# A change to a kernel

A Trainium2 kernel in raw Bass. Each change is traced through the code before it is run; then its result is given, and at the end why.

## The inputs

From the reference program:

~~~python
D_MODEL = 1024
BATCH = 1
SEQ = 256
DEPTH = 1
CHUNK = 64
D_CONV = 3 * D_MODEL // 4
CONV_WIDTH = 31
D_SSM = D_MODEL // 4
SSM_GROUP = 16
N_SSM_GROUPS = D_SSM // SSM_GROUP
SSM_STATE = 64
D_IN = 2 * D_CONV + D_SSM + 2 * D_MODEL
N_EXPERTS = 32
TOP_K = 4
D_FF_EXPERT = D_MODEL
SWIGLU_LIMIT = 7.0
SWIGLU_ALPHA = 1.702
MOE_BLOCK = 256
NORM_EPS = 1e-6
kernel_name = "hybrid_conformer_s5_moe_block"
_drawn_inputs = setup_inputs
def setup_inputs(seed: int = 0) -> dict:
    key = jax.random.key(seed)
    ks = jax.random.split(key, 32)
    f32 = jnp.float32
    L, D, G, P, H = DEPTH, D_MODEL, N_SSM_GROUPS, SSM_STATE, SSM_GROUP
    E, F = N_EXPERTS, D_FF_EXPERT
    def nrm(k, shape, scale):
        return jax.random.normal(k, shape, f32) * scale
    log_step = jax.random.uniform(ks[9], (L, G), f32, math.log(1e-3), math.log(1e-1))
    a_re = -0.5 + nrm(ks[7], (L, G, P), 0.01)
    a_im = math.pi * jnp.arange(P, dtype=f32)[None, None, :] + nrm(ks[8], (L, G, P), 0.01)
    return {
        "x": nrm(ks[0], (BATCH, SEQ, D), 1.0),
        "norm_mix_g": 1.0 + nrm(ks[1], (L, D), 0.05),
        "w_in": nrm(ks[2], (L, D, D_IN), D ** -0.5),
        "conv_w": nrm(ks[3], (L, CONV_WIDTH, D_CONV), CONV_WIDTH ** -0.5),
        "conv_b": nrm(ks[4], (L, D_CONV), 0.02),
        "conv_ln_g": 1.0 + nrm(ks[5], (L, D_CONV), 0.05),
        "conv_ln_b": nrm(ks[6], (L, D_CONV), 0.02),
        "w_conv_out": nrm(ks[10], (L, D_CONV, D), D_CONV ** -0.5),
        "ssm_a_re": a_re,
        "ssm_a_im": a_im,
        "ssm_log_step": log_step,
        "ssm_b_re": nrm(ks[11], (L, G, P, H), (2 * H) ** -0.5),
        "ssm_b_im": nrm(ks[12], (L, G, P, H), (2 * H) ** -0.5),
        "ssm_c_re": nrm(ks[13], (L, G, H, P), (2 * P) ** -0.5),
        "ssm_c_im": nrm(ks[14], (L, G, H, P), (2 * P) ** -0.5),
        "ssm_d": nrm(ks[15], (L, D_SSM), 1.0),
        "w_ssm_glu": nrm(ks[16], (L, D_SSM, D_SSM), D_SSM ** -0.5),
        "b_ssm_glu": nrm(ks[17], (L, D_SSM), 0.02),
        "w_ssm_out": nrm(ks[18], (L, D_SSM, D), D_SSM ** -0.5),
        "w_out": nrm(ks[19], (L, D, D), D ** -0.5),
        "norm_ffn_g": 1.0 + nrm(ks[20], (L, D), 0.05),
        "w_router": nrm(ks[21], (L, D, E), D ** -0.5),
        "b_router": nrm(ks[22], (L, E), 0.01),
        "w_gate_up": nrm(ks[23], (L, E, D, 2 * F), D ** -0.5),
        "b_gate_up": nrm(ks[24], (L, E, 2 * F), 0.02),
        "w_down": nrm(ks[25], (L, E, F, D), F ** -0.5),
        "b_down": nrm(ks[26], (L, E, D), 0.02),
        "norm_final_g": 1.0 + nrm(ks[27], (D,), 0.05),
    }
def setup_inputs(seed=0):
    import zlib
    import numpy as np
    out = dict(_drawn_inputs(seed))
    spreads = {}
    factors = {'conv_ln_b': 2.916,
     'ssm_a_re': 64.0,
     'b_ssm_glu': 7.726,
     'b_gate_up': 5.38,
     'b_down': 6.171,
     'ssm_a_im': 2.75,
     'ssm_b_re': 4.07,
     'ssm_b_im': 5.884,
     'ssm_c_re': 3.614,
     'ssm_c_im': 3.244}
    for name, (base, spread) in spreads.items():
        noise = np.random.default_rng([zlib.crc32(name.encode()), seed]).standard_normal(out[name].shape)
        drawn = base * np.exp(spread * noise) if base else spread * noise
        out[name] = __import__('jax').numpy.asarray(drawn.astype(out[name].dtype))
    for name, factor in factors.items():
        out[name] = (out[name] * factor).astype(out[name].dtype)
    return out
~~~

## The kernel

This version passes the check below. Parts that the changes do not touch are left out, as marked.

~~~python
import numpy as np
import concourse.bass as bass
from concourse import mybir
from contextlib import ExitStack
F32 = mybir.dt.float32
BF16 = mybir.dt.bfloat16
I32 = mybir.dt.int32
U32 = mybir.dt.uint32
ALU = mybir.AluOpType
ACT = mybir.ActivationFunctionType
AX = mybir.AxisListType
D = 1024
T = 256
TT = T // 128
KD = D // 128
DC = 768
KC = DC // 128
W = 31
DS = 256
G, P, H = 16, 64, 16
ST = G * P // 128
E = 32
TOPK = 4
FF = 1024
CAP = 64
MORE = T // CAP - 1
EPS = 1e-6
CH = 2048
SLOTS = 24
PER = 12
NCH = 15
WRING = 6
ORDER = [3, 0, 4, 1, 6, 5, 2] + list(range(7, 15))
TWO_PI = 6.283185307179586
C1 = 6.28125
C2 = float(np.float32(np.round((TWO_PI - C1) * 2 ** 20) / 2 ** 20))
C3 = float(TWO_PI - C1 - C2)
ROUND = 12582912.0
SCAN_TAPS = 4
WARM = 4, 8
LEVELS = 8
BLOCK_STEPS = 15
AGAIN_STEPS = 6
MORE_STEPS = MORE * BLOCK_STEPS + AGAIN_STEPS
def build(nc, x, norm_mix_g, w_in, conv_w, conv_b, conv_ln_g, conv_ln_b, w_conv_out,
          ssm_a_re, ssm_a_im, ssm_log_step, ssm_b_re, ssm_b_im, ssm_c_re, ssm_c_im, ssm_d,
          w_ssm_glu, b_ssm_glu, w_ssm_out, w_out, norm_ffn_g, w_router, b_router,
          w_gate_up, b_gate_up, w_down, b_down, norm_final_g, out):
    with ExitStack() as ctx:
        def sb(name, shape, dt=F32):
            return ctx.enter_context(nc.sbuf_tensor(name, shape, dt))
        def sem(name):
            return ctx.enter_context(nc.semaphore(name))
        ring = sb("ring", [128, SLOTS * CH])
        def at(slot, n, off=0):
            return ring[:, slot * CH + off:slot * CH + off + n]
        def grid(ap, *dims):
            names = "abcd"[:len(dims)]
            sizes = {c: d for c, d in zip(names[1:], dims[1:])}
            return ap.rearrange(f"p ({' '.join(names)}) -> p {' '.join(names)}", **sizes)
        wconv = grid(at(6, 3 * CH), KC, D)
        wssm = grid(at(12, CH), 2, D)
        wout = grid(at(13, 4 * CH), KD, D)
        wglu = grid(at(22, 512, 1536), 2, DS)
        cosT, sinT = grid(at(9, CH), ST, T), grid(at(10, CH), ST, T)
        braw = grid(at(11, 512), 2, 2, 128)
        bu = [grid(at(11, 512, 512 * i), 2, T) for i in range(2)]
# ... lines 68 to 76 left out
        PADT = T + W - 1
        vT = grid(at(21, KC * PADT), KC, PADT)
        silu = grid(at(21, KC * T), KC, T)
        conv = grid(at(22, KC * T), KC, T)
# ... lines 81 to 83 left out
        NX = len(xs)
# ... lines 85 to 100 left out
        hT = grid(area[:, 0:2048], KD, T)
# ... lines 102 to 105 left out
        sig_a = grid(area[:, 3072:3584], 2, T)
# ... lines 107 to 111 left out
        ident = sb("ident", [128, 128])
# ... lines 113 to 124 left out
        par = late[:, 0:54]
        taps = grid(late[:, 54:54 + KC * W], KC, W)
        mag = late[:, 240:248]
        par_rows = ring[0:54, 12 * CH:12 * CH + 128]
        tap_rows = at(22, DC)[0:W, :]
        ssb = grid(at(12, 256, 128), 2, ST, H)
        bbar = grid(at(12, 256, 384), 2, ST, H)
        btmp = grid(at(12, 128, 640), ST, H)
        pw = grid(at(12, LEVELS * 2 * ST, 768), LEVELS, 2, ST)
        brow = ring[0:1, 19 * CH + 1984:19 * CH + 1984 + E]
        sm = sb("sm", [128, 12])
        cld = grid(at(22, 256, 1024), 2, 2, P)
        gmask = at(12, 8, 1000)
        gpairs = at(12, 4, 1008)
        pmask = grid(at(12, 4, 996), 2, 2)
        hmask = at(12, 2, 1016)
        bank = [ctx.enter_context(nc.psum_tensor(f"bank{i}", [128, 512], F32)) for i in range(8)]
        zz = grid(bank[4][:, :], 2, T)
        def win_bank(n):
            return bank[5 + n % 3]
        p_ls, p_g, p_cb, p_lg, p_lb = par[:, 0:8], par[:, 8:16], par[:, 16:22], par[:, 22:28], par[:, 28:34]
        p_d, p_bg, p_re, p_im = par[:, 34:36], par[:, 36:38], par[:, 38:46], par[:, 46:54]
        log_steps = ring[0:ST, 12 * CH + 1018:12 * CH + 1020]
        ss, rstd, ss4 = sm[:, 0:2], sm[:, 2:4], sm[:, 4:8]
        top_sum, neg_top = sm[:, 8:10], sm[:, 10:12]
        dt8, th, lrdt, kk, rr, ra, den, t1, t2, fr, fi, pool_tmp = (at(12, ST, 900 + ST * n) for n in range(12))
        x_in = [sem(f"x_in{t}") for t in range(TT)]
        par_in = sem("par_in")
        tap_in = sem("tap_in")
        ls_rows = sem("ls_rows")
        ssm_in = sem("ssm_in")
        c_in = sem("c_in")
        bias_in = sem("bias_in")
# ... lines 158 to 166 left out
        stored = sem("stored")
        dve_own = sem("dve_own")
        pool_own = sem("pool_own")
        consts = sem("consts")
        params_pe = sem("params_pe")
        params_sb = sem("params_sb")
        x_sq = sem("x_sq")
        var_x = sem("var_x")
# ... lines 175 to 181 left out
        dve_th = sem("dve_th")
        act_mag = sem("act_mag")
        dve_rr = sem("dve_rr")
        act_sin = sem("act_sin")
        dve_f = sem("dve_f")
        tables = sem("tables")
        raw_ready = sem("raw_ready")
        rawT_pe = sem("rawT_pe")
        rawT_sb = sem("rawT_sb")
        win_pe = sem("win_pe")
        win_act = sem("win_act")
        win_dve = sem("win_dve")
        bu_pe = sem("bu_pe")
        bu_sb = sem("bu_sb")
        turned = sem("turned")
        scanned = sem("scanned")
        states = sem("states")
        y_pe = sem("y_pe")
        y_pre = sem("y_pre")
        y_gelu = sem("y_gelu")
        glu_pe = sem("glu_pe")
        glu_sig = sem("glu_sig")
        y_glu = sem("y_glu")
        conv_done = sem("conv_done")
        mean_pe = sem("mean_pe")
        centred = sem("centred")
# ... lines 208 to 266 left out
        def _(sp):
            for t in range(TT):
                sp.dma_start(x_sb[:, t, :], x[0, t * 128:t * 128 + 128, :]).then_inc(x_in[t], 16)
            sp.dma_start(log_steps, ssm_log_step[0].rearrange("(t g) -> t g", g=2)).then_inc(par_in, 16)
            r0 = ST
            for src, n in ((norm_mix_g, 8), (conv_b, 6), (conv_ln_g, 6), (conv_ln_b, 6), (ssm_d, 2), (b_ssm_glu, 2)):
                sp.dma_start(par_rows[r0:r0 + n, :], src[0].rearrange("(k p) -> k p", p=128)).then_inc(par_in, 16)
                r0 += n
            for src in (ssm_a_re, ssm_a_im):
                sp.dma_start(par_rows[r0:r0 + ST, :], src[0].rearrange("(t g) p -> t (g p)", g=2)).then_inc(par_in, 16)
                r0 += ST
            def load_win(c):
                if c >= WRING:
                    sp.wait_ge(win_pe, c - WRING + 1)
                sp.dma_start(grid(at(c % WRING, CH), KD, 256),
                             win_v[:, :, ORDER[c] * 256:ORDER[c] * 256 + 256]).then_inc(win_in[c % WRING], 16)
            load_win(0)
            sp.dma_start(tap_rows, conv_w[0]).then_inc(tap_in, 16)
            for ri, src in enumerate((ssm_c_re, ssm_c_im)):
                sp.dma_start(cld[:, ri, :, :], src[0].rearrange("(c g) h p -> (g h) c p", c=2)).then_inc(c_in, 16)
            for ri, src in enumerate((ssm_b_re, ssm_b_im)):
                sp.dma_start(ssb[:, ri, :, :], src[0].rearrange("(t g) p h -> (g p) t h", g=2)).then_inc(ssm_in, 16)
            load_win(1)
            for n in range(3):
                sp.dma_start(bias32[32 * n:32 * n + 32, :], b_gate_up[0]).then_inc(bias_in, 16)
            for c in range(2, WRING):
                load_win(c)
            sp.dma_start(wglu, w_ssm_glu[0].rearrange("(k p) n -> p k n", p=128)).then_inc(glu_in, 16)
            for c in range(WRING, NCH):
                load_win(c)
            sp.dma_start(wconv, w_conv_out[0].rearrange("(k p) n -> p k n", p=128)).then_inc(wconv_in, 16)
            sp.wait_ge(tables, 1)
            sp.wait_ge(dve_f, 1)
            sp.dma_start(wssm, w_ssm_out[0].rearrange("(k p) n -> p k n", p=128)).then_inc(wssm_in, 16)
            def load(e, j, half):
                if j < KD:
                    src, dst = gu_v[e, :, j, :], at(half * PER + j, CH)
                else:
                    c = j - KD
                    src, dst = dn_v[e, c // 2, :, c % 2 * 2:c % 2 * 2 + 2, :], grid(at(half * PER + j, CH), 2, D)
                sp.dma_start(dst, src).then_inc(pair_in[(half * PER + j) // 2], 16)
            def load_pair(e, j, half):
                if j < KD:
                    src, dst = gu_v[e, :, j:j + 2, :], grid(at(half * PER + j, 2 * CH), 2, CH)
                else:
                    src, dst = dn_v[e, (j - KD) // 2], grid(at(half * PER + j, 2 * CH), 4, D)
                sp.dma_start(dst, src).then_inc(pair_in[(half * PER + j) // 2], 16)
            sp.wait_ge(y_pe, ST)
            sp.dma_start(gffn, norm_ffn_g.to_broadcast([128, D])).then_inc(ffn_in, 16)
            sp.dma_start(wrt, w_router[0].rearrange("(p k) n -> p k n", p=128)).then_inc(ffn_in, 16)
            sp.dma_start(brow, b_router).then_inc(ffn_in, 16)
            sp.dma_start(bdown, b_down[0]).then_inc(down_in, 16)
            sp.wait_ge(states, ST)
            load(1, 11, 1)
            load(0, 9, 0)
            load(0, 10, 0)
            def load_over_win(js):
                for j in js:
                    sp.wait_ge(win_pe, NCH - WRING + (j - (NCH - WRING)) % WRING + 1)
                    load(0, j, 0)
            load_over_win((3, 4, 5, 0))
            sp.wait_ge(biasb_ready, 1)
            sp.dma_start(wout, w_out[0].rearrange("(k p) n -> p k n", p=128)).then_inc(wout_in, 16)
            load_over_win((1, 2))
            sp.wait_ge(silu_ready, KC)
            load(1, 10, 1)
            sp.wait_ge(ssm_pe, 4)
# ... lines 334 to 371 left out
        def _(pool):
            own = [0]
            def link(ins):
                own[0] += 1
                ins.then_inc(pool_own, 1)
                pool.wait_ge(pool_own, own[0])
            g = nc.gpsimd
            link(g.memset(ident[:, :], 0.0))
            g.affine_select(out=ident[:, :], in_=ident[:, :], compare_op=ALU.not_equal, fill=1.0, base=0,
                            pattern=[[-1, 128]], channel_multiplier=1).then_inc(consts, 1)
            g.memset(ones_1, 1.0).then_inc(ones_ready, 1)
            pool.wait_ge(par_in, 16 * 9)
            g.tensor_copy(par_rows[0:ST, :].rearrange("t (g p) -> t g p", g=2),
                          log_steps.unsqueeze(2).to_broadcast([ST, 2, P])).then_inc(ls_rows, 1)
            g.memset(vT[:, :, 0:W - 1], 0.0).then_inc(consts, 1)
            link(g.memset(gmask, 1.0))
            link(g.affine_select(out=gmask, in_=gmask, compare_op=ALU.is_ge, fill=0.0, base=0,
# ... lines 389 to 400 left out
            for ri in range(2):
                for ct in range(2):
                    ins = g.tensor_tensor(grid(at(23, 128, (2 * ct + ri) * 128), 2, P),
                                          cld[:, ri, ct, :].unsqueeze(1).to_broadcast([128, 2, P]),
                                          pmask[:, ri, :].unsqueeze(2).to_broadcast([128, 2, P]), ALU.mult)
            ins.then_inc(raw_ready, 1)
            link(g.memset(esel[:, :], 0.0))
            for s in range(3):
                link(g.affine_select(out=esel[:, :], in_=esel[:, :], compare_op=ALU.not_equal, fill=1.0,
                                     base=-E * s, pattern=[[-1, E + 1]], channel_multiplier=1))
            g.memset(esel[:, E:E + 1], 0.0).then_inc(consts, 1)
            g.iota(iota[:, :], pattern=[[1, T]], base=0, channel_multiplier=0,
                   allow_small_or_imprecise_dtypes=True).then_inc(consts, 1)
            pool.wait_ge(dve_f, 1)
            for ri in range(2):
                for ct in range(2):
                    ins = g.tensor_tensor(grid(at(11, 128, (2 * ct + ri) * 128), 4, 2, H),
                                          bbar[:, ri, 4 * ct:4 * ct + 4, :].unsqueeze(2).to_broadcast([128, 4, 2, H]),
                                          hmask.unsqueeze(1).unsqueeze(3).to_broadcast([128, 4, 2, H]), ALU.mult)
            ins.then_inc(raw_ready, 1)
            pool.wait_ge(act_sin, 2)
            link(g.memset(cosT[:, :, 0:1], 1.0))
            link(g.memset(sinT[:, :, 0:1], 0.0))
            for k in range(LEVELS):
                L = 1 << k
# ... lines 426 to 445 left out
            pool.wait_ge(tables, 1)
            for t in range(ST):
                pool.wait_ge(bu_sb, t + 1)
                if t >= 2:
# ... lines 450 to 458 left out
                pool.wait_ge(turned, t + 1)
            g.memset(rank[:, :, E:E + 1], -1.0).then_inc(consts, 1)
            g.memset(gate[:, :, E:E + 1], 0.0).then_inc(consts, 1)
            g.memset(spT[:, :, :, :], 0.0).then_inc(spT_sb, 1)
            pool.wait_ge(y_pe, ST)
            g.memset(ones, 1.0).then_inc(consts, 1)
            link(g.memset(tri, 1.0))
            g.affine_select(out=tri, in_=tri, compare_op=ALU.is_gt, fill=0.0, base=0,
                            pattern=[[1, 128]], channel_multiplier=-1).then_inc(consts, 1)
        @block.scalar
        def _(act):
            s = nc.scalar
            for t in range(TT):
                act.wait_ge(x_in[t], 16)
                s.activation(squares[:, t, :], x_sb[:, t, :], ACT.Square, accum_out=ss[:, t:t + 1]).then_inc(x_sq, 1)
            act.wait_ge(var_x, 1)
            s.activation(rstd, ss, ACT.Sqrt).then_inc(std_x, 1)
            act.wait_ge(params_pe, 1)
            s.activation(par[:, :], bank[7][:, 0:54], ACT.Copy).then_inc(params_sb, 1)
            act.wait_ge(spread_pe, 1)
            s.activation(rstd_all, bank[6][:, 0:T], ACT.Copy).then_inc(rstd_sb, 1)
            act.wait_ge(params_sb, 1)
            s.activation(dt8, p_ls, ACT.Exp).then_inc(act_dt, 1)
            act.wait_ge(params_pe, 2)
            s.activation(taps[:, :, :], bank[7][:, 64:64 + KC * W].rearrange("p (k w) -> p k w", w=W), ACT.Copy)\
                .then_inc(params_sb, 1)
            act.wait_ge(dve_th, 1)
            s.activation(mag, lrdt, ACT.Exp).then_inc(act_mag, 1)
            act.wait_ge(dve_rr, 1)
            s.activation(pw[:, 0, 1, :], rr, ACT.Sin).then_inc(act_sin, 1)
            s.activation(pw[:, 0, 0, :], ra, ACT.Sin).then_inc(act_sin, 1)
            def take(n):
                c = ORDER[n]
                src = win_bank(n)[:, :]
                act.wait_ge(win_pe, n + 1)
                if c in (3, 4, 5):
                    if c > 3:
                        act.wait_ge(win_dve, c - 3)
                    s.activation(sig_a, grid(src, 2, T), ACT.Sigmoid).then_inc(win_act, 1)
                elif c == 6:
                    s.activation(uT, grid(src, 2, T), ACT.Copy).then_inc(win_act, 1)
                elif c < 11:
                    s.activation(gateC[:, 2 * (c - 7):2 * (c - 7) + 2, :], grid(src, 2, T), ACT.Sigmoid).then_inc(win_act, 1)
                else:
                    s.activation(gateS[:, 2 * (c - 11):2 * (c - 11) + 2, :], grid(src, 2, T), ACT.Sigmoid).then_inc(win_act, 1)
            def bu_copy(t):
                act.wait_ge(bu_pe, t + 1)
                if t >= 2:
                    act.wait_ge(turned, t - 1)
                s.activation(bu[t % 2], grid(bank[t % 2][:, :], 2, T), ACT.Copy).then_inc(bu_sb, 1)
            take(0)
            act.wait_ge(rawT_pe, 1)
            s.activation(cT, grid(bank[0][:, :], 2, 2, 128), ACT.Copy).then_inc(rawT_sb, 1)
            take(2)
            act.wait_ge(rawT_pe, 2)
            s.activation(bT, grid(bank[1][:, :], 2, 2, 128), ACT.Copy).then_inc(rawT_sb, 1)
            take(4)
            take(5)
            bu_copy(0)
            bu_copy(1)
            bu_copy(2)
            take(7)
            bu_copy(3)
            act.wait_ge(tables, 1)
            for n in (8, 9, 10, 11):
                take(n)
                bu_copy(n - 4)
            for n in (12, 13):
                take(n)
            act.wait_ge(y_pre, 1)
            s.activation(ygelu, yglu, ACT.Gelu_apprx_tanh).then_inc(y_gelu, 1)
            for k in range(KC):
                act.wait_ge(centred, k + 1)
                s.activation(silu[:, k, :], conv[:, k, :], ACT.Square).then_inc(conv_sq, 1)
            take(14)
            act.wait_ge(glu_pe, 1)
            for m in range(2):
                s.activation(uT[:, m, :], bank[2][:, m * T:m * T + T], ACT.Sigmoid, bias=p_bg[:, m:m + 1]).then_inc(glu_sig, 1)
            act.wait_ge(var_c, 1)
            s.activation(rstdc, rstdc, ACT.Sqrt).then_inc(std_c, 1)
            for k in range(KC):
                act.wait_ge(scaled, k + 1)
                s.activation(silu[:, k, :], conv[:, k, :], ACT.Silu, scale=p_lg[:, k:k + 1], bias=p_lb[:, k:k + 1])\
                    .then_inc(silu_ready, 1)
            for t in range(TT):
# ... lines 544 to 551 left out
                act.wait_ge(var_h, t + 1)
                s.activation(rstd[:, t:t + 1], ss[:, t:t + 1], ACT.Sqrt).then_inc(std_h, 1)
                act.wait_ge(h2T_pe, 2 * t + 1)
                s.activation(h2T[:, t, 0:4, :], grid(bank[4 + 2 * t][:, :], 4, 128), ACT.Copy).then_inc(h2T_act, 1)
            for t in range(TT):
                act.wait_ge(top8, t + 1)
                s.activation(pe4[:, t, :], v8[:, t, 0:TOPK], ACT.Exp, bias=neg_top[:, t:t + 1],
                             accum_out=top_sum[:, t:t + 1]).then_inc(probs, 1)
            act.wait_ge(gmT_pe, 1)
            s.activation(gmT, bank[7][0:E, 0:T], ACT.Copy).then_inc(gmT_sb, 1)
            def h_row_copy():
                return s.activation(hrow, bank[6][:, :], ACT.Copy)
            def h_T_copy():
                return s.activation(heT, grid(bank[7][:, :], 4, 128), ACT.Copy)
            def a_T_copy():
                return s.activation(actT, grid(bank[4][:, :], 4, 128), ACT.Copy)
            def y_row_copy():
                return s.activation(yrow, bank[6][:, :], ACT.Copy)
            def sigmoid():
                return s.activation(sg, gc, ACT.Sigmoid, scale=1.702)
            def spread_copy():
                s.activation(spT[0:64, 0, :, :], grid(bank[5][0:64, 0:T], 2, 128), ACT.Copy)
                return s.activation(spT[64:128, 1, :, :], grid(bank[5][64:128, 0:T], 2, 128), ACT.Copy)
# ... lines 575 to 620 left out
            for t in range(TT):
# ... lines 622 to 626 left out
                act.wait_ge(var_f, t + 1)
                s.activation(rstd[:, t:t + 1], ss[:, t:t + 1], ACT.Sqrt).then_inc(std_f, 1)
        @block.vector
        def _(dve):
            v = nc.vector
            own = [0]
            def link(ins):
                own[0] += 1
                ins.then_inc(dve_own, 1)
                dve.wait_ge(dve_own, own[0])
            def var_of_sum(n):
                return v.tensor_scalar(ss, ss, 1.0 / n, EPS, ALU.mult, ALU.add)
# ... lines 639 to 641 left out
            link(v.reciprocal(rstd, rstd))
            dve.wait_ge(consts, 1)
            for t in range(TT):
                v.tensor_scalar(diag[:, t, :], ident[:, :], rstd[:, t:t + 1], None, ALU.mult).then_inc(diag_ready, 1)
            dve.wait_ge(params_sb, 1)
            dve.wait_ge(rstd_sb, 1)
            for k in range(KD):
# ... lines 649 to 678 left out
            link(v.tensor_tensor(fi, fi, den, ALU.mult))
            dve.wait_ge(ssm_in, 32)
            frb = fr.unsqueeze(2).to_broadcast([128, ST, H])
            fib = fi.unsqueeze(2).to_broadcast([128, ST, H])
            link(v.tensor_tensor(btmp[:, :, :], ssb[:, 1, :, :], fib, ALU.mult))
            link(v.tensor_tensor(bbar[:, 0, :, :], ssb[:, 0, :, :], frb, ALU.mult))
            link(v.tensor_tensor(bbar[:, 0, :, :], bbar[:, 0, :, :], btmp[:, :, :], ALU.subtract))
            link(v.tensor_tensor(btmp[:, :, :], ssb[:, 0, :, :], fib, ALU.mult))
            link(v.tensor_tensor(bbar[:, 1, :, :], ssb[:, 1, :, :], frb, ALU.mult))
            v.tensor_tensor(bbar[:, 1, :, :], bbar[:, 1, :, :], btmp[:, :, :], ALU.add).then_inc(dve_f, 1)
            def gated(j):
                n = ORDER.index(j)
                dve.wait_ge(win_pe, n + 1)
                dve.wait_ge(win_act, (1, 2, 4)[j])
                v.tensor_tensor(vT[:, 2 * j:2 * j + 2, W - 1:PADT], sig_a, grid(win_bank(n)[:, :], 2, T),
                                ALU.mult).then_inc(win_dve, 1)
                dve.wait_ge(win_dve, j + 1)
            last_tap = {}
            def taps_of(j, ws):
                for w in ws:
                    for k in (2 * j, 2 * j + 1):
                        src, acc = vT[:, k, w:w + T], bank[2][:, k % 2 * T:k % 2 * T + T]
                        if w == 0:
                            ins = v.tensor_scalar(acc, src, taps[:, k, 0:1], p_cb[:, k:k + 1], ALU.mult, ALU.add)
                        else:
                            dve.wait_ge(dve_own, last_tap[k])
                            ins = v.scalar_tensor_tensor(conv[:, k, :] if w == W - 1 else acc, src, taps[:, k, w:w + 1], acc,
                                                         ALU.mult, ALU.add)
                        if w == W - 1:
                            ins.then_inc(conv_done, 1)
                        else:
                            own[0] += 1
                            last_tap[k] = own[0]
                            ins.then_inc(dve_own, 1)
            dve.wait_ge(consts, 2)
            gated(0)
            dve.wait_ge(raw_ready, 1)
            dve.wait_ge(params_sb, 2)
            taps_of(0, range(W))
            gated(1)
            taps_of(1, range(W))
            gated(2)
            for t in range(ST):
                dve.wait_ge(turned, t + 1)
                for ri in range(2):
                    last = v.tensor_tensor_scan(zz[:, ri, :], mag[:, t:t + 1].to_broadcast([128, T]), wz[t % 2][:, ri, :],
                                                0.0, ALU.mult, ALU.add)
                last.then_inc(scanned, 1)
                dve.wait_ge(scanned, t + 1)
                if t >= NX:
                    dve.wait_ge(y_pe, t - NX + 1)
                cb = cosT[:, t, :].unsqueeze(1).to_broadcast([128, 2, T])
                sb_ = sinT[:, t, :].unsqueeze(1).to_broadcast([128, 2, T])
                v.tensor_tensor(xs[t % NX], zz, cb, ALU.mult)
                link(v.tensor_tensor(zz, zz, sb_, ALU.mult))
                v.tensor_tensor(xs[t % NX][:, 0, :], xs[t % NX][:, 0, :], zz[:, 1, :], ALU.subtract)
                v.tensor_tensor(xs[t % NX][:, 1, :], xs[t % NX][:, 1, :], zz[:, 0, :], ALU.add).then_inc(states, 1)
                taps_of(2, range(SCAN_TAPS * t, SCAN_TAPS * (t + 1) if t < ST - 1 else W))
                dve.wait_ge(states, t + 1)
            dve.wait_ge(conv_done, KC)
            dve.wait_ge(y_pe, ST)
            dve.wait_ge(turned, ST)
            for c in range(2):
                last = v.scalar_tensor_tensor(yglu[:, c, :], uT[:, c, :], p_d[:, c:c + 1], bank[3][:, c * T:c * T + T],
                                              ALU.mult, ALU.add)
            last.then_inc(y_pre, 1)
            dve.wait_ge(mean_pe, 1)
            link(v.tensor_scalar(mean, bank[0][:, 0:T], 1.0 / DC, None, ALU.mult))
            for k in range(KC):
                v.tensor_tensor(conv[:, k, :], conv[:, k, :], mean, ALU.subtract).then_inc(centred, 1)
            dve.wait_ge(glu_sig, 2)
            v.tensor_tensor(yglu, ygelu, uT, ALU.mult).then_inc(y_glu, 1)
# ... lines 751 to 753 left out
            link(v.reciprocal(rstdc, rstdc))
            dve.wait_ge(centred, KC)
            for k in range(KC):
                v.tensor_tensor(conv[:, k, :], conv[:, k, :], rstdc, ALU.mult).then_inc(scaled, 1)
            dve.wait_ge(bias_in, 48)
            for n in (96, 64):
                link(v.tensor_copy(biasb[0:n, :], bias32[0:n, :]))
                link(v.tensor_tensor(bias32[0:n, :], bias32[0:n, :], biasb[0:n, :], ALU.subtract))
            v.tensor_copy(biasb[0:32, :], bias32[0:32, :]).then_inc(biasb_ready, 1)
            dve.wait_ge(win_act, 12)
            for j in range(4):
                dve.wait_ge(ssm_pe, j + 1)
# ... lines 766 to 774 left out
            def row_var(t):
                link(v.tensor_tensor(ss[:, t:t + 1], ss4[:, 2 * t:2 * t + 1], ss4[:, 2 * t + 1:2 * t + 2], ALU.add))
                return v.tensor_scalar(ss[:, t:t + 1], ss[:, t:t + 1], 1.0 / D, EPS, ALU.mult, ALU.add)
            def normed(t, dst, g, ready):
                link(v.reciprocal(rstd[:, t:t + 1], rstd[:, t:t + 1]))
                for h in range(2):
                    c = slice(h * 512, h * 512 + 512)
                    last = v.scalar_tensor_tensor(dst[:, c], bank[2 * t + h][:, :], rstd[:, t:t + 1], g[:, c], ALU.mult, ALU.mult)
                    last.then_inc(ready, 1)
            def normed_by_k(t):
                link(v.reciprocal(rstd[:, t:t + 1], rstd[:, t:t + 1]))
                dst = rows[:, t, :].rearrange("a (k p) -> a p k", p=128)
                for h in range(2):
                    p, c = slice(h * 64, h * 64 + 64), slice(h * 512, h * 512 + 512)
                    v.scalar_tensor_tensor(dst[:, p, :], grid(bank[2 * t + h][:, :], 64, KD), rstd[:, t:t + 1],
                                           grid(gffn[:, c], 64, KD), ALU.mult, ALU.mult).then_inc(h_ready, 1)
            dve.wait_ge(ffn_in, 48)
            dve.wait_ge(consts, 4)
            selv = sel.rearrange("p (t k) e -> p t k e", t=TT)
            for t in range(TT):
# ... lines 795 to 802 left out
                link(v.max(out=v8[:, t, :], in_=lg[:, t, :]))
                v.tensor_scalar(neg_top[:, t:t + 1], v8[:, t, 0:1], -1.0, None, ALU.mult).then_inc(top8, 1)
                link(v.max_index(out=idx8[:, t, :], in_max=v8[:, t, :], in_values=lg[:, t, :]))
                link(v.tensor_copy(idxf[:, t, :], idx8[:, t, :]))
# ... lines 807 to 824 left out
            def picks(e, slot, buf):
                for t in range(TT):
                    v.tensor_scalar(pick[:, t, :], slot, rank[:, t, bass.ds(e, 1)], None, ALU.is_equal)
                return v.tensor_copy(onehot[:, buf, :], esel[:, bass.ds(e, 1)].to_broadcast([96, CAP]))
            def spreads(e, slot):
                both = slot.unsqueeze(1).to_broadcast([128, 2, CAP])
                for t in range(TT):
                    last = v.tensor_scalar(spread[:, t, :, :], both, rank[:, t, bass.ds(e, 1)], gate[:, t, bass.ds(e, 1)],
                                           ALU.is_equal, ALU.mult)
                return last
            def clip_gate():
                return v.tensor_scalar(gc, bank[4][:, :], 7.0, None, ALU.min)
            def clip_lin():
                return v.tensor_scalar(lc, bank[5][:, :], 7.0, -7.0, ALU.min, ALU.max)
            def lin_times_gate():
                return v.scalar_tensor_tensor(lc, lc, 1.0, gc, ALU.add, ALU.mult)
            def times_sigmoid():
                return v.tensor_tensor(gc.rearrange("a (m p) -> a p m", p=128), grid(lc, 128, 4), grid(sg, 128, 4), ALU.mult)
# ... lines 843 to 854 left out
            with dve.Fori(0, E // 2) as i:
                for half in range(2):
                    e = i * 2 + half
                    dve.wait_ge(h_pe, e + 1)
                    picks(e + 1, first, 1 - half).then_inc(pick_ready, 1)
                    dve.wait_ge(chunk_used, e * PER + KD)
                    clip_gate().then_inc(g_clip, 1)
                    clip_lin().then_inc(lin_ready, 1)
# ... lines 863 to 898 left out
        def _(pe):
            mm, tr = nc.tensor.matmul, nc.tensor.transpose
            pe.wait_ge(consts, 1)
            for t in range(TT):
                pe.wait_ge(x_in[t], 16)
                for k in range(KD):
                    tr(bank[k // 2][:, (k % 2) * T + t * 128:(k % 2) * T + t * 128 + 128],
                       x_sb[:, t, k * 128:k * 128 + 128], ident[:, :])
            pe.wait_ge(par_in, 16 * 9)
            pe.wait_ge(ls_rows, 1)
            tr(bank[7][:, 0:54], par_rows[:, :], ident[0:54, 0:54]).then_inc(params_pe, 1)
            pe.wait_ge(ones_ready, 1)
            for t in range(TT):
                pe.wait_ge(diag_ready, t + 1)
                last = mm(bank[6][:, t * 128:t * 128 + 128], ones_1, diag[:, t, :], start=True, stop=True)
            last.then_inc(spread_pe, 1)
            ACT_TAKES = {n: i + 1 for i, n in enumerate([0, 2, 4, 5] + list(range(7, NCH)))}
            DVE_TAKES = {1: 1, 3: 2, 6: 3}
            def freed(n):
                if n in DVE_TAKES:
                    pe.wait_ge(win_dve, DVE_TAKES[n])
                else:
                    pe.wait_ge(win_act, ACT_TAKES[n])
            def project(n, ms=(0, 1)):
                if n >= 3 and 0 in ms:
                    freed(n - 3)
                pe.wait_ge(win_in[n % WRING], 16 * (n // WRING + 1))
                w = grid(at(n % WRING, CH), KD, 256)
                for m in ms:
                    for k in range(KD):
                        if n == 0 and m == 0:
                            pe.wait_ge(hT_ready, k + 1)
                        last = mm(win_bank(n)[:, m * T:m * T + T], w[:, k, m * 128:m * 128 + 128], hT[:, k, :],
                                  start=(k == 0), stop=(k == KD - 1))
                if 1 in ms:
                    last.then_inc(win_pe, 1)
            def raw_transpose(raw, b):
                for ct in range(2):
                    for ri in range(2):
                        last = tr(bank[b][:, (2 * ct + ri) * 128:(2 * ct + ri) * 128 + 128], raw[:, ct, ri, :], ident[:, :])
                last.then_inc(rawT_pe, 1)
            def bu_pair(t0):
                if t0 >= 2:
                    pe.wait_ge(bu_sb, t0)
                for ri in range(2):
                    for t in (t0, t0 + 1):
                        r = slice(t % 4 * 32, t % 4 * 32 + 32)
                        last = mm(bank[t % 2][:, ri * T:ri * T + T], bT[r, t // 4, ri, :], uT[r, t // 4, :], start=True, stop=True)
                        if ri == 1:
                            last.then_inc(bu_pe, 1)
            def y_pair(t0):
                pe.wait_ge(states, t0 + 2)
                for ri in range(2):
                    for t in (t0, t0 + 1):
                        r = slice(t % 4 * 32, t % 4 * 32 + 32)
                        last = mm(bank[3][r, t // 4 * T:t // 4 * T + T], cT[:, t // 4, ri, r], xs[t % NX][:, ri, :],
                                  start=(ri == 0), stop=(ri == 1))
                        if ri == 1:
                            last.then_inc(y_pe, 1)
            project(0)
            pe.wait_ge(tap_in, 16)
            pe.wait_ge(params_sb, 1)
            for k in range(KC):
                last = tr(bank[7][:, 64 + k * W:64 + k * W + W], tap_rows[:, k * 128:k * 128 + 128], ident[0:W, 0:W])
            last.then_inc(params_pe, 1)
            project(1)
            pe.wait_ge(raw_ready, 1)
            pe.wait_ge(params_sb, 2)
            raw_transpose(craw, 0)
            project(2)
            project(3)
            pe.wait_ge(raw_ready, 2)
            raw_transpose(braw, 1)
            project(4)
            project(5)
            pe.wait_ge(rawT_sb, 2)
            freed(4)
            bu_pair(0)
            project(6)
            bu_pair(2)
            project(7)
            project(8)
            bu_pair(4)
            project(9)
            project(10)
            bu_pair(6)
            project(11)
            y_pair(0)
            project(12)
            y_pair(2)
            project(13)
            y_pair(4)
            project(14, (0,))
            y_pair(6)
            pe.wait_ge(consts, 7)
            pe.wait_ge(conv_done, KC)
            pe.wait_ge(bu_sb, ST)
            for k in range(KC):
                last = mm(bank[0][:, 0:T], ones, conv[:, k, :], start=(k == 0), stop=(k == KC - 1))
# ... lines 998 to 1038 left out
            def h2_transposes(t):
                pe.wait_ge(h_ready, 2 * t + 2)
                for k in range(KD):
                    last = tr(bank[4 + 2 * t + k // 4][:, k % 4 * 128:k % 4 * 128 + 128],
                              rows[:, t, k * 128:k * 128 + 128], ident[:, :])
                    if k % 4 == 3:
                        last.then_inc(h2T_pe, 1)
            def logits(t):
                pe.wait_ge(h2T_act, t + 1)
                pe.wait_ge(h2T_dve, t + 1)
                for k in range(KD):
                    mm(bank[4 + 2 * t][:, 0:E], h2T[:, t, k, :], wrt[:, k, :], start=(k == 0), stop=False)
                mm(bank[4 + 2 * t][:, 0:E], ones[0:1, :], brow[:, :], start=False, stop=True).then_inc(logits_pe, 1)
            def stay_warm(n):
                for _ in range(n):
                    mm(bank[5][:, 0:128], ident[:, :], ident[:, :], start=True, stop=True)
# ... lines 1055 to 1073 left out
            stay_warm(WARM[1])
            pe.wait_ge(consts, 8)
            pe.wait_ge(mask_ready, TT)
            mm(bank[5][:, 0:E], tri, mask[:, 0, :], start=True, stop=True)
            mm(bank[5][:, E:2 * E], ones, mask[:, 0, :], start=True, stop=False)
            mm(bank[5][:, E:2 * E], tri, mask[:, 1, :], start=False, stop=True)
            mm(bank[5][0:1, 2 * E:3 * E], ones[:, 0:1], mask[:, 0, :], start=True, stop=False)
            mm(bank[5][0:1, 2 * E:3 * E], ones[:, 0:1], mask[:, 1, :], start=False, stop=True).then_inc(cum_pe, 1)
            pe.wait_ge(gates_ready, 1)
            for t in range(TT):
                last = tr(bank[7][0:E, t * 128:t * 128 + 128], gate[:, t, 0:E], ident[:, :])
            last.then_inc(gmT_pe, 1)
            def down_bias(n):
                return mm(bank[n][:, :], gmT[:, n // 2 * 128:n // 2 * 128 + 128], bdown[:, n % 2 * 512:n % 2 * 512 + 512],
                          start=False, stop=False, skip_group_check=True)
            def gather():
                for t in range(TT):
                    for h in range(2):
                        last = mm(bank[6][64 * h:64 * h + 64, :], pick[:, t, :], rows[:, t, h * 512:h * 512 + 512],
                                  start=(t == 0), stop=(t == TT - 1))
                return last
            def transposes(src, b):
                for m in range(4):
                    last = tr(bank[b][:, m * 128:m * 128 + 128], src[:, m * 128:m * 128 + 128], ident[:, :])
                return last
            def spread_transposes():
                for t in range(TT):
                    last = tr(bank[5][:, t * 128:t * 128 + 128], spread[:, t, :, :].rearrange("p a b -> p (a b)"), ident[:, :])
                return last
# ... lines 1103 to 1119 left out
            def down(half, uses=None):
                for k in range(KD):
                    if uses is not None and k % 4 == 0:
                        pe.wait_ge(pair_in[(half * PER + KD + k // 2) // 2], uses)
                    w = grid(at(half * PER + KD + k // 2, CH), 2, D)
                    for h in range(2):
                        last = mm(bank[6][64 * h:64 * h + 64, :], actT[:, k % 4, k // 4 * 64:k // 4 * 64 + 64],
                                  w[:, k % 2, h * 512:h * 512 + 512], start=(k == 0), stop=(k == KD - 1))
                    if uses is not None and k % 2:
                        last.then_inc(chunk_used, 1)
                return last
            def scatter():
                for n in range(4):
                    last = mm(bank[n][:, :], spT[:, n % 2, n // 2, :], yrow, start=False, stop=False, skip_group_check=True)
                return last
# ... lines 1135 to 1201 left out
_INS = ["x", "norm_mix_g", "w_in", "conv_w", "conv_b", "conv_ln_g", "conv_ln_b", "w_conv_out",
# ... lines 1203 to 1205 left out
def kernel(**inputs):
    import concourse.bacc as bacc
    from concourse.bass_utils import run_bass_kernel_spmd
    nc = bacc.Bacc("TRN2", target_bir_lowering=False, num_devices=1, dynamic_dma_scratch_size=64)
    arrays = {n: np.ascontiguousarray(inputs[n]) for n in _INS}
    args = [nc.dram_tensor(n, arrays[n].shape, F32, kind="ExternalInput").ap() for n in _INS]
    out = nc.dram_tensor("out", (1, T, D), F32, kind="ExternalOutput").ap()
    build(nc, *args, out)
    r = run_bass_kernel_spmd(nc, [arrays], core_ids=[0])
    return r.results[0]["out"]
~~~

## The check

Each version is built for the chip and then run in the instruction-level simulator with its race detector on. The run must end, and the outputs must be finite and agree with the reference within bounds. A version can fail by a data race, a semaphore race, a deadlock, NaN or inf, wrong values, a read of memory that it has not written, or a refusal by the build. The simulator fills memory that was never written with NaN and refuses most reads of bytes that still belong to an earlier tile.

## Change 1, to the kernel above

~~~diff
--- before.py
+++ after.py
@@ -36,7 +36,8 @@
 C2 = float(np.float32(np.round((TWO_PI - C1) * 2 ** 20) / 2 ** 20))
 C3 = float(TWO_PI - C1 - C2)
 ROUND = 12582912.0
-SCAN_TAPS = 4
+SCAN_TAPS = 8
+LEAD = 10
 WARM = 4, 8
 LEVELS = 8
 BLOCK_STEPS = 15
@@ -142,6 +143,7 @@
         zz = grid(bank[4][:, :], 2, T)
         def win_bank(n):
             return bank[5 + n % 3]
+        half_bank = [[bank[5][:, 0:T], bank[4][:, 0:T]], [bank[6][:, 0:T], bank[3][:, 0:T]]]
         p_ls, p_g, p_cb, p_lg, p_lb = par[:, 0:8], par[:, 8:16], par[:, 16:22], par[:, 22:28], par[:, 28:34]
         p_d, p_bg, p_re, p_im = par[:, 34:36], par[:, 36:38], par[:, 38:46], par[:, 46:54]
         log_steps = ring[0:ST, 12 * CH + 1018:12 * CH + 1020]
@@ -191,6 +193,8 @@
         win_pe = sem("win_pe")
         win_act = sem("win_act")
         win_dve = sem("win_dve")
+        half_pe = sem("half_pe")
+        half_sig = sem("half_sig")
         bu_pe = sem("bu_pe")
         bu_sb = sem("bu_sb")
         turned = sem("turned")
@@ -281,12 +285,12 @@
                 sp.dma_start(grid(at(c % WRING, CH), KD, 256),
                              win_v[:, :, ORDER[c] * 256:ORDER[c] * 256 + 256]).then_inc(win_in[c % WRING], 16)
             load_win(0)
+            load_win(1)
             sp.dma_start(tap_rows, conv_w[0]).then_inc(tap_in, 16)
+            for ri, src in enumerate((ssm_b_re, ssm_b_im)):
+                sp.dma_start(ssb[:, ri, :, :], src[0].rearrange("(t g) p h -> (g p) t h", g=2)).then_inc(ssm_in, 16)
             for ri, src in enumerate((ssm_c_re, ssm_c_im)):
                 sp.dma_start(cld[:, ri, :, :], src[0].rearrange("(c g) h p -> (g h) c p", c=2)).then_inc(c_in, 16)
-            for ri, src in enumerate((ssm_b_re, ssm_b_im)):
-                sp.dma_start(ssb[:, ri, :, :], src[0].rearrange("(t g) p h -> (g p) t h", g=2)).then_inc(ssm_in, 16)
-            load_win(1)
             for n in range(3):
                 sp.dma_start(bias32[32 * n:32 * n + 32, :], b_gate_up[0]).then_inc(bias_in, 16)
             for c in range(2, WRING):
@@ -468,6 +472,8 @@
         @block.scalar
         def _(act):
             s = nc.scalar
+            act.wait_ge(consts, 1)
+            s.activation(neg_top, ident[:, 0:2], ACT.Sqrt)
             for t in range(TT):
                 act.wait_ge(x_in[t], 16)
                 s.activation(squares[:, t, :], x_sb[:, t, :], ACT.Square, accum_out=ss[:, t:t + 1]).then_inc(x_sq, 1)
@@ -479,14 +485,18 @@
             s.activation(rstd_all, bank[6][:, 0:T], ACT.Copy).then_inc(rstd_sb, 1)
             act.wait_ge(params_sb, 1)
             s.activation(dt8, p_ls, ACT.Exp).then_inc(act_dt, 1)
-            act.wait_ge(params_pe, 2)
-            s.activation(taps[:, :, :], bank[7][:, 64:64 + KC * W].rearrange("p (k w) -> p k w", w=W), ACT.Copy)\
-                .then_inc(params_sb, 1)
             act.wait_ge(dve_th, 1)
             s.activation(mag, lrdt, ACT.Exp).then_inc(act_mag, 1)
             act.wait_ge(dve_rr, 1)
             s.activation(pw[:, 0, 1, :], rr, ACT.Sin).then_inc(act_sin, 1)
             s.activation(pw[:, 0, 0, :], ra, ACT.Sin).then_inc(act_sin, 1)
+            act.wait_ge(half_pe, 1)
+            s.activation(sig_a[:, 0, :], half_bank[0][0], ACT.Sigmoid).then_inc(half_sig, 1)
+            act.wait_ge(params_pe, 2)
+            s.activation(taps[:, :, :], bank[7][:, 64:64 + KC * W].rearrange("p (k w) -> p k w", w=W), ACT.Copy)\
+                .then_inc(params_sb, 1)
+            act.wait_ge(win_pe, 1)
+            s.activation(sig_a[:, 1, :], half_bank[0][1], ACT.Sigmoid).then_inc(win_act, 1)
             def take(n):
                 c = ORDER[n]
                 src = win_bank(n)[:, :]
@@ -506,7 +516,6 @@
                 if t >= 2:
                     act.wait_ge(turned, t - 1)
                 s.activation(bu[t % 2], grid(bank[t % 2][:, :], 2, T), ACT.Copy).then_inc(bu_sb, 1)
-            take(0)
             act.wait_ge(rawT_pe, 1)
             s.activation(cT, grid(bank[0][:, :], 2, 2, 128), ACT.Copy).then_inc(rawT_sb, 1)
             take(2)
@@ -693,31 +702,54 @@
                 v.tensor_tensor(vT[:, 2 * j:2 * j + 2, W - 1:PADT], sig_a, grid(win_bank(n)[:, :], 2, T),
                                 ALU.mult).then_inc(win_dve, 1)
                 dve.wait_ge(win_dve, j + 1)
+            def gated_half(m):
+                if m == 0:
+                    dve.wait_ge(half_pe, 2)
+                    dve.wait_ge(half_sig, 1)
+                else:
+                    dve.wait_ge(win_pe, 2)
+                    dve.wait_ge(win_act, 1)
+                ins = v.tensor_tensor(vT[:, m, W - 1:PADT], sig_a[:, m, :], half_bank[1][m], ALU.mult)
+                if m == 0:
+                    link(ins)
+                else:
+                    ins.then_inc(win_dve, 1)
+                    dve.wait_ge(win_dve, 1)
             last_tap = {}
-            def taps_of(j, ws):
-                for w in ws:
-                    for k in (2 * j, 2 * j + 1):
-                        src, acc = vT[:, k, w:w + T], bank[2][:, k % 2 * T:k % 2 * T + T]
-                        if w == 0:
-                            ins = v.tensor_scalar(acc, src, taps[:, k, 0:1], p_cb[:, k:k + 1], ALU.mult, ALU.add)
+            def tap(k, w):
+                src, acc = vT[:, k, w:w + T], bank[2][:, k % 2 * T:k % 2 * T + T]
+                if w == 0:
+                    if k >= 2:
+                        dve.wait_ge(conv_done, k - 1)
+                    ins = v.tensor_scalar(acc, src, taps[:, k, 0:1], p_cb[:, k:k + 1], ALU.mult, ALU.add)
+                else:
+                    dve.wait_ge(dve_own, last_tap[k])
+                    ins = v.scalar_tensor_tensor(conv[:, k, :] if w == W - 1 else acc, src, taps[:, k, w:w + 1], acc,
+                                                 ALU.mult, ALU.add)
+                if w == W - 1:
+                    ins.then_inc(conv_done, 1)
+                else:
+                    own[0] += 1
+                    last_tap[k] = own[0]
+                    ins.then_inc(dve_own, 1)
+            lanes = [[(k, w) for k in range(half, KC, 2) for w in range(W)] for half in range(2)]
+            order = lanes[0][:LEAD]
+            for n in range(KC // 2 * W):
+                order += lanes[0][LEAD + n:LEAD + n + 1] + lanes[1][n:n + 1]
+            def taps_of(some):
+                for k, w in some:
+                    if w == 0 and k in (1, 2, 4):
+                        if k == 1:
+                            gated_half(1)
                         else:
-                            dve.wait_ge(dve_own, last_tap[k])
-                            ins = v.scalar_tensor_tensor(conv[:, k, :] if w == W - 1 else acc, src, taps[:, k, w:w + 1], acc,
-                                                         ALU.mult, ALU.add)
-                        if w == W - 1:
-                            ins.then_inc(conv_done, 1)
-                        else:
-                            own[0] += 1
-                            last_tap[k] = own[0]
-                            ins.then_inc(dve_own, 1)
+                            gated(k // 2)
+                    tap(k, w)
             dve.wait_ge(consts, 2)
-            gated(0)
             dve.wait_ge(raw_ready, 1)
+            gated_half(0)
             dve.wait_ge(params_sb, 2)
-            taps_of(0, range(W))
-            gated(1)
-            taps_of(1, range(W))
-            gated(2)
+            scanning = len(order) - SCAN_TAPS * ST
+            taps_of(order[:scanning])
             for t in range(ST):
                 dve.wait_ge(turned, t + 1)
                 for ri in range(2):
@@ -733,7 +765,7 @@
                 link(v.tensor_tensor(zz, zz, sb_, ALU.mult))
                 v.tensor_tensor(xs[t % NX][:, 0, :], xs[t % NX][:, 0, :], zz[:, 1, :], ALU.subtract)
                 v.tensor_tensor(xs[t % NX][:, 1, :], xs[t % NX][:, 1, :], zz[:, 0, :], ALU.add).then_inc(states, 1)
-                taps_of(2, range(SCAN_TAPS * t, SCAN_TAPS * (t + 1) if t < ST - 1 else W))
+                taps_of(order[scanning + SCAN_TAPS * t:scanning + SCAN_TAPS * (t + 1)])
                 dve.wait_ge(states, t + 1)
             dve.wait_ge(conv_done, KC)
             dve.wait_ge(y_pe, ST)
@@ -928,10 +960,12 @@
                     for k in range(KD):
                         if n == 0 and m == 0:
                             pe.wait_ge(hT_ready, k + 1)
-                        last = mm(win_bank(n)[:, m * T:m * T + T], w[:, k, m * 128:m * 128 + 128], hT[:, k, :],
-                                  start=(k == 0), stop=(k == KD - 1))
+                        last = mm(half_bank[n][m] if n < 2 else win_bank(n)[:, m * T:m * T + T],
+                                  w[:, k, m * 128:m * 128 + 128], hT[:, k, :], start=(k == 0), stop=(k == KD - 1))
                 if 1 in ms:
                     last.then_inc(win_pe, 1)
+                elif n < 2:
+                    last.then_inc(half_pe, 1)
             def raw_transpose(raw, b):
                 for ct in range(2):
                     for ri in range(2):
@@ -955,13 +989,15 @@
                                   start=(ri == 0), stop=(ri == 1))
                         if ri == 1:
                             last.then_inc(y_pe, 1)
-            project(0)
+            project(0, (0,))
+            project(1, (0,))
             pe.wait_ge(tap_in, 16)
             pe.wait_ge(params_sb, 1)
             for k in range(KC):
                 last = tr(bank[7][:, 64 + k * W:64 + k * W + W], tap_rows[:, k * 128:k * 128 + 128], ident[0:W, 0:W])
             last.then_inc(params_pe, 1)
-            project(1)
+            project(0, (1,))
+            project(1, (1,))
             pe.wait_ge(raw_ready, 1)
             pe.wait_ge(params_sb, 2)
             raw_transpose(craw, 0)
~~~

### Trace

1. The hunks, in order.
 - `SCAN_TAPS` 4→8 and `LEAD = 10`: tap schedule only.
 - `half_bank`: views of banks 5, 4 (chunk 0, halves 0 and 1) and 6, 3 (chunk 1).
 - New semaphores `half_pe` and `half_sig`.
 - SP: `load_win(1)` moves ahead of the taps, and the `ssm_b` loads go ahead of the `ssm_c` loads.
 - ACT: a first Sqrt of `ident[:, 0:2]` into `neg_top`. The taps copy moves after the Sin pair, between two half sigmoids that replace `take(0)`.
 - DVE: `gated_half`, `tap`, `lanes`, `order`, and a new `taps_of`.
 - PE: `project` selects `half_bank` for n < 2, and projections 0 and 1 are split around the tap transposes.

2. SP. `load_win(1)` has c < WRING, so it waited on nothing before and waits on nothing now. The `ssm_b` and `ssm_c` loads keep separate counters, `ssm_in` and `c_in`, and their targets `ssb` (slot 12, from 128) and `cld` (slot 22, from 1024) are disjoint. `load_win(6)` still waits `win_pe >= 1`, which only `project(0, (1,))` raises, after both halves have read slot 0. No new overlap.

3. The new Sqrt: is `ident` written? `act.wait_ge(consts, 1)` is met by the `affine_select` behind the linked memset, the first `consts` increment on Pool. The values are 0 and 1, so the root is finite. `neg_top` is `sm[:, 10:12]`, apart from `ss`, `rstd`, `ss4` and `top_sum`. DVE overwrites it much later, before `top8`, after waiting for many later ACT increments. ACT is strict FIFO by the Trainium skill's TensorE page, so those waits cover the unsignalled Sqrt. Harmless.

4. PE banks before the split. Do banks 3, 4, 5 and 6 hold live data? The printed PE start puts x transposes in banks 0 to 3, the spread in bank 6 and params in bank 7. `project(0, (0,))` waits `hT_ready` 1 through 8 before its last stationary steps, and writes bank 5, unused so far. `project(1, (0,))` then writes bank 6: the spread was copied by ACT, and DVE waits `rstd_sb` before making hT, so hT_ready 8 orders it. Bank 3 held x transposes for k = 6, 7, the source of hT; the hT lines are left out, but `hT_ready` 8 marks that work complete. Bank 4 has no earlier writer on the printed PE stream. So all four are free.

5. Counts for `half_pe` and `win_pe`. `project(0,(0,))` gives half_pe 1, `project(1,(0,))` gives 2. The second halves have `1 in ms`, giving win_pe 1 and 2. `project(14, (0,))` has n ≥ 2 and raises nothing. For ms=(1,), the `hT_ready` wait is skipped, but PE has already passed it. Later chunks therefore keep win_pe = n + 1.

6. Bank pairs in flight. ACT reads bank 5 on half_pe 1 while PE goes to banks 6, 7, 4, 3. The taps copy reads bank 7 on `params_pe` 2; PE next writes bank 7 in `project(2)`, behind `pe.wait_ge(params_sb, 2)`. Bank 4 is read on win_pe 1, when its group is complete, and PE then writes bank 3. `project(3)` writes bank 5 behind `freed(0)`, win_act 1, which the later ACT instruction raises; FIFO covers the bank 5 read. `project(4)` writes bank 6 behind win_dve 1, raised by `gated_half(1)` after the linked `gated_half(0)`. The PSUM page's bank × quadrant collision does not arise here.

7. Banks 3 and 4 afterwards. `zz` is bank 4: DVE writes it in the scan, after `gated_half(1)` waited win_act 1, so ACT's read is over. Bank 3 is next written by `y_pair(0)`, behind `states` 2, later than DVE's own read. Both reuses are ordered.

8. `gated_half` operands. Half 0 waits half_pe 2 and half_sig 1; half 1 waits win_pe 2 and win_act 1. Each takes one PSUM input and one SBUF input of [128, 256] and writes `vT[:, m, 30:286]`, 256 wide. Half 0 is closed by `link`, half 1 by the win_dve 1 wait, so the taps read finished data. The next write of `sig_a`, `take(2)` with c = 4, waits win_dve 1.

9. Is win_act still 1, 2, 3, 4 at those takes? The half-1 sigmoid gives 1, take(2) 2, take(4) 3, take(5) 4. `gated(1)` and `gated(2)` ask for 2 and 4. They agree.

10. The tap order. Each lane has 3 × 31 = 93 entries. `order` is 10 entries plus 83 of lane 0 and 93 of lane 1, 186 in all. First: (0,0) to (0,9), then (0,10), (1,0), where `gated_half(1)` runs. (2,0) is lane index 31, n = 21, at position 52; (4,0) is index 62, n = 52, position 114. `scanning` is 186 − 64 = 122, so `gated(2)` precedes the scan. The slices at t = 0, 3, 7 are 122–130, 146–154, 178–186; nothing is lost.

11. Does the shared accumulator in bank 2 get overwritten early? (2,0) waits conv_done 1: (0,30) was at n = 20. (3,0), n = 31, waits 2: (1,30) was at n = 30. (4,0) waits 3: (2,30) at n = 51. (5,0), n = 62, waits 4: (3,30) at n = 61. The finish order is exactly 0, 1, 2, 3, so each wait names the right tap. Every increment comes from DVE alone.

12. Same-engine hazards: each w > 0 waits `last_tap[k]`, a `dve_own` value set by the previous tap of k. Links inside the scan advance the same `own` in program order, so no wait exceeds what has been issued. The w = 30 tap writes `conv` and is covered by conv_done.

13. Can the split deadlock? ACT's Sin pair needs dve_rr; the hidden DVE lines leading there cannot be checked for a params_sb 2 wait, but the printed one stands after them. Then ACT waits half_pe 1, which PE raises once hT and the `win_in[0]` load are there. PE's tap transposes need `params_sb` 1 and tap_in. DVE waits raw_ready 1, which needs Pool and `c_in`, not the projections. PE's project(9) waits win_dve 3 from `gated(2)`, which needs win_pe 7 and win_act 4; take(5) needs win_dve 2 from `gated(1)`, needing win_pe 4. PE reaches project(6) with win_dve 2. bu_pair(4) needs bu_sb 4, hence turned 2, before any scan result is visibly required. The chain moves.

14. `conv` in slot 22 overlaps `tap_rows` and `cld`. Its first write, (0,30), comes after params_sb 2 and raw_ready 1, so both are consumed. `vT` for k = 2, 3 is now also read during the scan (up to position 133). The placement of `xs` and `wz` is left out; nothing printed puts them in slot 21.

15. The riskiest new access is the reuse of bank 3 and bank 4 for second halves; `hT_ready` 8 before, and win_act 1 with states 2 after, close it. The leftover risk is buffer placement in the omitted lines. The forecast is that the check should be met.

Verdict before the run: it passes the check (chance of passing: 85 in 100).

### Result

The version passed the check.

## Why change 1 passed

A near version failed with a data race:

~~~text
RaceCondition: Single-core race (core 0)
WRITE(bank2) without proper synchronization with prior op READ(bank2) which is DVE instruction #118, but this WRITE is only synchronized with DVE instructions through #117.
[cut]
~~~

From that version to this one:

~~~diff
--- before.py
+++ after.py
@@ -720,4 +720,6 @@
                 src, acc = vT[:, k, w:w + T], bank[2][:, k % 2 * T:k % 2 * T + T]
                 if w == 0:
+                    if k >= 2:
+                        dve.wait_ge(conv_done, k - 1)
                     ins = v.tensor_scalar(acc, src, taps[:, k, 0:1], p_cb[:, k:k + 1], ALU.mult, ALU.add)
                 else:
~~~

The place most easily broken is the reuse of a half of bank 2. The last tap of channel k-2 (w = 30) reads `acc` and raises only `conv_done`, so the `dve_own` count that `tap` waits on does not cover it. The w = 0 tap of channel k then overwrites the same `acc`. The line that orders them is `dve.wait_ge(conv_done, k - 1)`, in `tap`.

The near version lacks exactly that wait. Its message reports a WRITE to bank2 against a READ by DVE #118, with the write synchronized only through #117. The pair is likely (1,30) and (3,0): just before (1,30) in `order` stands (2,9), and (2,10), between (1,30) and (3,0), waits only for (2,9). That matches "through #117". For k = 2 and 4, `gated(k // 2)` also runs just before the w = 0 tap and its `win_dve` wait covers the earlier reads. For k = 3 and 5 nothing else does.

The former kernel called `gated(1)` and `gated(2)` between the channel pairs, and their `win_dve` waits covered both halves at once; interleaving the lanes took that away for odd k.

The deciding rule, that a same-engine overwrite of a pending read must be synchronized with that read where, as in the `w = 0` tap, the overwriting instruction does not itself read those bytes, comes from the message. The Trainium skill's VectorE page measures only read-after-write.

On a chip. No chip run of this version is shown, and a pass in the simulator leaves that open.

The trace in hindsight. Step 11 decided it: it matched each `conv_done` wait to its finishing tap, with (3,0) at n = 31 after (1,30) at n = 30, and (5,0) at n = 62 after (3,30) at n = 61. The recount agrees, as do positions 52, 114, 122 and 133. Step 14 is false in one detail: the last tap of k = 2, (2,30), stands at n = 51, position 112, before the scan begins at 122, so of k = 2 and 3 only k = 3 is read during the scan; the verdict does not rest on it. Step 13 rested on left-out DVE and Pool lines, and step 14 on the unseen placement of `xs` and `wz`; the pass settles both for the simulator. Step 15 named the bank 3 and bank 4 reuse as riskiest, while the near version's run points at bank 2.

To carry over. When work on one engine is interleaved into two lanes that reuse an accumulator, check for each reuse which wait covers the last read of the old value, since a wait that once stood between whole blocks may now cover only one lane.
